# A change to a kernel

A Trainium2 kernel in raw Bass. Each change is traced through the code before it is run; then its result is given, and at the end why.

## The inputs

From the reference program:

~~~python
D_MODEL = 2048
BATCH = 1
SEQ = 256
DEPTH = 1
ATT_HEAD_DIM = 128
ATT_HEADS = D_MODEL // ATT_HEAD_DIM
ATT_KV_HEADS = ATT_HEADS // 4
ATT_GROUP = ATT_HEADS // ATT_KV_HEADS
WINDOW = 128
BLOCK = 128
ROPE_THETA = 10000.0
RWKV_HEAD_DIM = 64
RWKV_HEADS = D_MODEL // RWKV_HEAD_DIM
RWKV_DIM = RWKV_HEADS * RWKV_HEAD_DIM
DECAY_LORA = max(32, int(round(1.8 * D_MODEL ** 0.5 / 32)) * 32)
ICLR_LORA = max(32, int(round(1.8 * D_MODEL ** 0.5 / 32)) * 32)
GATE_LORA = max(32, int(round(0.6 * D_MODEL ** 0.8 / 32)) * 32)
D_FF = 4 * D_MODEL
NORM_EPS = 1e-6
GN_EPS = 64e-5
MASK_VALUE = -1e30
Q_COLS = ATT_HEADS * ATT_HEAD_DIM
KV_COLS = ATT_KV_HEADS * ATT_HEAD_DIM
SHIFT_SIZES = [RWKV_DIM, RWKV_DIM, RWKV_DIM, DECAY_LORA, DECAY_LORA, ICLR_LORA, ICLR_LORA, GATE_LORA]
SHIFT_COLS = sum(SHIFT_SIZES)
IN_SIZES = [Q_COLS, KV_COLS, KV_COLS, SHIFT_COLS, D_MODEL, D_MODEL]
IN_COLS = sum(IN_SIZES)
kernel_name = 'hybrid_swa_rwkv7_sandwich_block'
def setup_inputs(seed: int = 0) -> dict:
    key = jax.random.key(seed)
    ks = jax.random.split(key, 26)
    f32 = jnp.float32
    nrm = lambda k, shape, scale: scale * jax.random.normal(k, shape, f32)
    gain = lambda k: 1.0 + 0.05 * jax.random.normal(k, (DEPTH, D_MODEL), f32)
    return {
        'x': jax.random.normal(ks[0], (BATCH, SEQ, D_MODEL), f32),
        'norm_pre_mix': gain(ks[1]),
        'w_in': nrm(ks[2], (DEPTH, D_MODEL, IN_COLS), D_MODEL ** -0.5),
        'mu_shift': jax.random.uniform(ks[3], (DEPTH, SHIFT_COLS), f32),
        'attn_sink': nrm(ks[4], (DEPTH, ATT_HEADS), 0.5),
        'w0_fwd': jax.random.uniform(ks[5], (DEPTH, RWKV_DIM), f32, -4.0, 0.5),
        'w_up_fwd': nrm(ks[6], (DEPTH, DECAY_LORA, RWKV_DIM), 0.1),
        'w0_bwd': jax.random.uniform(ks[7], (DEPTH, RWKV_DIM), f32, -4.0, 0.5),
        'w_up_bwd': nrm(ks[8], (DEPTH, DECAY_LORA, RWKV_DIM), 0.1),
        'a0_fwd': nrm(ks[9], (DEPTH, RWKV_DIM), 0.1),
        'a_up_fwd': nrm(ks[10], (DEPTH, ICLR_LORA, RWKV_DIM), 0.1),
        'a0_bwd': nrm(ks[11], (DEPTH, RWKV_DIM), 0.1),
        'a_up_bwd': nrm(ks[12], (DEPTH, ICLR_LORA, RWKV_DIM), 0.1),
        'g_up': nrm(ks[13], (DEPTH, GATE_LORA, RWKV_DIM), GATE_LORA ** -0.5),
        'k_k': 0.85 + nrm(ks[14], (DEPTH, RWKV_DIM), 0.05),
        'k_a': 1.0 + nrm(ks[15], (DEPTH, RWKV_DIM), 0.05),
        'r_k': nrm(ks[16], (DEPTH, RWKV_DIM), 0.1),
        'ln_x_gain': gain(ks[17]),
        'ln_x_bias': nrm(ks[18], (DEPTH, RWKV_DIM), 0.01),
        'w_out': nrm(ks[19], (DEPTH, D_MODEL, D_MODEL), D_MODEL ** -0.5),
        'norm_post_mix': gain(ks[20]),
        'norm_pre_ffn': gain(ks[21]),
        'w_ffn_up': nrm(ks[22], (DEPTH, D_MODEL, D_FF), D_MODEL ** -0.5),
        'w_ffn_down': nrm(ks[23], (DEPTH, D_FF, D_MODEL), D_FF ** -0.5),
        'norm_post_ffn': gain(ks[24]),
    }
def setup_inputs(seed=0):
    import zlib
    import numpy as np
    out = dict(_drawn_inputs(seed))
    spreads = {}
    factors = {'attn_sink': 8.0, 'a0_fwd': 2.713, 'a0_bwd': 2.847, 'k_k': 3.049, 'ln_x_bias': 8.0}
    for name, (base, spread) in spreads.items():
        noise = np.random.default_rng([zlib.crc32(name.encode()), seed]).standard_normal(out[name].shape)
        drawn = base * np.exp(spread * noise) if base else spread * noise
        out[name] = __import__('jax').numpy.asarray(drawn.astype(out[name].dtype))
    for name, factor in factors.items():
        out[name] = (out[name] * factor).astype(out[name].dtype)
    return out
~~~

## The kernel

This version passes the check below. Parts that the changes do not touch are left out, as marked.

~~~python
from contextlib import ExitStack
import numpy as np
import concourse.bass as bass
from concourse import mybir
D = 2048
T = 256
P = 128
KT = D // P
HD = 128
KVH = 4
GRP = 4
PAIRS = D // P
# ... lines 13 to 17 left out
DECAY_E = float(np.exp(-0.5))
P0SCALE = 2.0 ** 56
LV = 7
Q0, K0, V0 = 0, D, D + 512
SH0 = D + 1024
R0, RK0, RV0 = SH0, SH0 + D, SH0 + 2 * D
# ... lines 24 to 30 stand in the diff
PARAMS_A = ["mu_shift", "w0_fwd", "w0_bwd", "a0_fwd", "a0_bwd"]
PARAMS_B = ["k_k", "k_a", "r_k", "ln_x_gain", "ln_x_bias", "norm_pre_mix", "norm_pre_ffn"]
class Sig:
    def __init__(self, sem, per=1, base=0):
        self.sem, self.per, self.base = sem, per, base
    def n(self, count):
        return self.base + count
    def at(self, i, k=None):
        return self.base + self.per * i + (self.per if k is None else k)
    def before(self, i):
        return self.base + self.per * i
def constants():
    c = np.zeros((P, C_END), np.float32)
    s, t = np.arange(P)[:, None], np.arange(P)[None, :]
    c[:, C_ID:C_ID + P] = s == t
    c[:, C_GM:C_GM + 128] = s < t
    c[:, C_GM + 128:C_GM + 256] = s <= t
    c[:, C_GM + 256:C_GM + 384] = s > t
    c[:, C_GM + 384:C_GM + 512] = s >= t
    lm = np.zeros((P, LV, 2, P), np.float16)
    for l in range(LV):
# ... lines 52 to 54 left out
        bwd = sib & (t // m % 2 == 0) & (s // m % 2 == 1)
        if l == 0:
            lm[:, 0, 0], lm[:, 0, 1] = bwd + np.eye(P), fwd + np.eye(P)
# ... lines 58 to 64 stand in the diff
    a = np.zeros((P, CA_END), np.float32)
    pos = np.arange(T, dtype=np.float32)
    inv = (np.float32(10000.0) ** (-np.arange(0, HD, 2, dtype=np.float32) / np.float32(HD))).astype(np.float32)
    ang = (pos[None, :] * inv[:, None]).astype(np.float32)
    a[:, CA_COS:CA_COS + T] = np.concatenate([np.cos(ang), np.cos(ang)], 0)
    a[:, CA_SIN:CA_SIN + T] = np.concatenate([-np.sin(ang), np.sin(ang)], 0)
    j = np.arange(T)[None, :]
    for qb in range(2):
        q = np.arange(P)[:, None] + qb * P
        a[:, CA_MASK + qb * T:CA_MASK + (qb + 1) * T] = np.where(np.abs(j - q) <= 128, 0.0, -1e30)
    return c, a, lm
def block_kernel(nc, I, cst_d, csa_d, lm_d, out_d):
# ... lines 77 to 80 left out
    with ctx:
# ... lines 82 to 90 left out
        cst = sb("cst", [P, C_END])
        lmk = sb("lmk", [P, LV, 2, P], mybir.dt.float16)
        pA = sb("pA", [P, 112])
        pB = sb("pB", [P, 112])
        small = sb("small", [P, 64])
        cells = sb("cells", [P, 8])
# ... lines 97 to 103 stand in the diff
        lact = sb("lact", [P, 4, T], stack=mixers)
        gact = sb("gact", [P, 2, T], stack=mixers)
        muL = sb("muL", [P, 6], stack=mixers)
# ... lines 107 to 128 left out
        Dm = sb("Dm", [P, 2, 4, P], f32r, stack=rw)
# ... lines 130 to 132 left out
        def inverse_of(d, q):
            return DT[:, 1 - d, q, :]
# ... lines 135 to 140 left out
        sh = sb("sh", [P, 3, T], stack=rw)
        nb = sb("nb", [P, 3, T], stack=rw)
        gt = sb("gt", [P, T], stack=rw)
        gup = sb("gup", [P, T], stack=rw)
        upw = sb("upw", [P, 4, P], stack=rw)
        upg = sb("upg", [P, 2, P], stack=rw)
        AR = [sb(f"AR{d}", [P, 2, T], stack=rw) for d in range(2)]
# ... lines 148 to 158 left out
        rk = sb("rk", [P, T], stack=rw)
        rep = sb("rep", [P, 2, P], stack=rw)
        Vt = sb("Vt", [P, 2, P], stack=rw)
# ... lines 162 to 168 left out
        ysb = sb("ysb", [P, T], stack=rw)
        yc = sb("yc", [P, T], stack=rw)
        ysq = sb("ysq", [P, T], stack=rw)
        bon = sb("bon", [P, T], stack=rw)
# ... lines 173 to 188 left out
        for name, per in dict(
            ld_x=1, ld_c=1, ld_c2=1, ld_p=1, n_sq=8, n_st=2, n_pow=1, x_n=2, x_tp=1, x_hi=1, x_lo=1, prm_ms=1,
            prm_tp=1, prm_ev=1, exp_ms=1,
            k_r1=1, k_r=1, v_tp=1, v_tok=1, q_r1=4, q_r=4, sc=4, sc_m=4, mx=4, mx2=4, neg=4,
            ex=4, esink=4, den=4, rden=4, prn=4, p_tp=4, p_T=4, pv=4, o_ev=4,
# ... lines 194 to 202 stand in the diff
        ).items():
            s[name] = sig(name, per)
        CHARGED = [w_lo, d_evac] + [s[n] for n in (
            "k_r1", "q_r1", "k_r", "q_r", "v_tp", "sc", "sc_m", "esink", "p_tp", "p_T", "o_ev", "ga_m", "lg", "y5", "due", "dum",
            "ye", "rese", "y1", "ym", "y3", "sme", "asc", "kbtp", "gate_t", "shifted", "up_sq", "up_re", "dn", "dn_acc", "o_cp")]
        for x in CHARGED:
            x.base = 1
# ... lines 210 to 215 stand in the diff
                return 16 * (u_static // 3 + 1)
            return 16 * ((u_static - U_GA) // 4 + 1) + (16 * U_GA // 3 if u_static % 4 < 3 else 0)
        block = ctx.enter_context(nc.Block())
        @block.sync
        def _(sp):
            def load(u_static, u_count, src, n=P, style="B"):
# ... lines 222 to 228 left out
                sp.dma_start(dst, src).then_inc(raw_full[slot].sem, 16)
# ... lines 230 to 235 left out
            sp.dma_start(cst[:], cst_d).then_inc(s["ld_c"].sem, 16)
# ... lines 237 to 279 left out
            def pair_ups(i):
                if not isinstance(i, int) or i > 0:
                    sp.wait_ge(s["lg"].sem, s["lg"].before(i))
                for j, name in enumerate(("w_up_fwd", "w_up_bwd", "a_up_fwd", "a_up_bwd")):
                    sp.dma_start(upw[0:DL, j, :], I[name][0][:, bass.ds(P * i, P)]).then_inc(s["up_ld"].sem, 16)
                sp.dma_start(upg[:], I["g_up"][0][:, bass.ds(P * i, P)].rearrange("(k p) c -> p k c", p=P)).then_inc(s["up_ld"].sem, 16)
# ... lines 286 to 315 left out
        def _(act):
            A = nc.scalar
            def cut_hi(u_static, u, half=None):
                if half == 1:
                    A.activation(whi[:, u_static % 2, 1024:], raw[:, u_static % 4, 1024:], ACT.Copy).then_inc(w_hi.sem, 1)
# ... lines 321 to 326 left out
                if half is None:
                    A.activation(whi[:, u_static % 2, :], raw[:, slot, :], ACT.Copy).then_inc(w_hi.sem, 1)
# ... lines 329 to 342 left out
            def cut_attention(u_static, i=0):
# ... lines 344 to 347 left out
                A.activation(whi[:, u_static % 2, :], raw[:, slot, :], ACT.Copy).then_inc(w_hi.sem, 1)
            def evacuate(j, g, u_static, u):
                act.wait_ge(w_used.sem, w_used.n(u + 1))
                bank = PB[u_static % 2]
                if j == 1:
                    act.wait_ge(s["v_tp"].sem, s["v_tp"].before(g))
                    A.activation(vf[:], bank[:, 0:T], ACT.Copy).then_inc(d_evac.sem, 1)
                    return
                if j == 0:
                    act.wait_ge(s["q_r1"].sem, s["q_r1"].before(g))
# ... lines 358 to 362 left out
                A.activation(tokA[64:P, 1, :], bank[0:64, 0:T], ACT.Copy).then_inc(d_evac.sem, 1)
# ... lines 364 to 368 left out
            def turned(g, h):
                act.wait_ge(s["p_tp"].sem, s["p_tp"].at(g, h + 1))
                A.activation(prT[:].rearrange("p a b -> p (a b)"), PB[5][:, :], ACT.Copy).then_inc(s["p_T"].sem, 1)
# ... lines 372 to 375 left out
            def exponentials(g, h):
                act.wait_ge(s["neg"].sem, s["neg"].at(g, h + 1))
                act.wait_ge(s["p_tp"].sem, s["p_tp"].at(g, h - 1) if h >= 2 else s["p_tp"].before(g))
# ... lines 379 to 383 left out
            def step(j, g, hg, u_static, i=0):
# ... lines 385 to 395 left out
                if j == 2 and g is not None:
                    act.wait_ge(s["v_tp"].sem, s["v_tp"].at(g))
                    A.activation(vtok[:].rearrange("p a b -> p (a b)"), PB[2][:, 0:T], ACT.Copy).then_inc(s["v_tok"].sem, 1)
# ... lines 399 to 423 left out
            for j in range(6):
# ... lines 425 to 431 left out
                A.activation(raw4[0:n, 0, 1:T + 1], PB[u % 2][0:n, 0:T], ACT.Copy).then_inc(d_evac.sem, 1)
# ... lines 433 to 436 left out
                elif j >= 4:
                    A.activation(gact[:, j - 4, :], gact[:, j - 4, :], ACT.Tanh, scale=0.5).then_inc(s["lo_act"].sem, 1)
            def dense(j, i):
                u = U_RW + j
                act.wait_ge(w_used.sem, w_used.n(4 * i + u + 1))
                if j < 3:
                    act.wait_ge(s["shifted"].sem, s["shifted"].before(i))
                else:
                    act.wait_ge(s["gate_t"].sem, s["gate_t"].before(i))
                slot = (1, 0, 2, 3)[j]
                A.activation(raw4[:, slot, 1:T + 1], PB[u % 2][:, 0:T], ACT.Copy).then_inc(d_evac.sem, 1)
            def cut_pair(j, i, half=None):
                if i is not None:
                    cut_hi(U_RW + j + 2, 4 * i + U_RW + j + 2, half)
            def decays(n):
                act.wait_ge(s["kbtp"].sem, s["kbtp"].before(n))
# ... lines 453 to 456 left out
                x.then_inc(s["tws"].sem, 1)
            def decays_exp(n):
                act.wait_ge(s["tws"].sem, s["tws"].at(n))
                for d in range(2):
                    A.activation(dec[d][:], tw[d][:], ACT.Exp, scale=-0.5 * DECAY_E, bias=-0.5 * DECAY_E).then_inc(s["decs"].sem, 1)
            def rates(n):
# ... lines 463 to 466 left out
                x.then_inc(s["tas"].sem, 1)
            def squares(n):
                act.wait_ge(s["shifted"].sem, s["shifted"].at(n))
                A.activation(sq, sh[:, 1, :], ACT.Square, scale=pB[:, bass.ds(n, 1)]).then_inc(s["sqd"].sem, 1)
            def key_parts(n):
                A.activation(kA[:], sh[:, 1, :], ACT.Copy, scale=der[:, bass.ds(64 + n, 1)])
                A.activation(kB[:], sh[:, 1, :], ACT.Copy, scale=der[:, bass.ds(80 + n, 1)]).then_inc(s["kAB"].sem, 1)
                A.activation(rk[:], sh[:, 0, :], ACT.Copy, scale=pB[:, bass.ds(32 + n, 1)]).then_inc(s["rkd"].sem, 1)
# ... lines 475 to 490 stand in the diff
                    for d in range(2):
                        nn = 2 * (l - 1) + d + 1
                        if l < LV - 1:
                            if l == 1:
                                w("dt0", d + 1)
# ... lines 496 to 498 left out
                            A.activation(in_blocks(TS[d][:].rearrange("p a b -> p (a b)"), l), woven(DT, l, 2 * d, 2).bitcast(f32), ACT.Copy)\
                                .then_inc(s["tse"].sem, 1)
                        w("wmm", nn)
                        A.activation(W[d][:].rearrange("p a b -> p (a b)"), PB[4 - d][:, 0:T], ACT.Copy).then_inc(s["wev"].sem, 1)
# ... lines 503 to 507 left out
                A.activation(KB[:].rearrange("p a b -> p (a b)"), PB[3][:, :], ACT.Copy).then_inc(s["kbs2"].sem, 1)
                if d1 is not None:
                    dense(3, d1)
                for c in range(2):
                    w("rhsm", c + 1)
                    A.activation(rhs[:].rearrange("p a b -> p (a b)"), PB[4][:, 0:T], ACT.Copy).then_inc(s["rhsc"].sem, 1)
# ... lines 514 to 516 left out
                    A.activation(U[:, c, :, :].rearrange("p a b -> p (a b)"), PB[5][:, 0:T], ACT.Copy).then_inc(s["ue"].sem, 1)
                    if c == 0:
                        if n is not None:
                            decays_exp(n)
                        cut_pair(3, d1, 0)
# ... lines 522 to 524 left out
                        cut_pair(3, d1, 1)
                        if n is not None:
                            key_parts(n)
                        if d2 is not None:
                            dense(0, d2)
                    else:
                        cut_pair(0, d2, 0)
# ... lines 532 to 542 stand in the diff
                A.activation(yc[:], yc[:], ACT.Identity, scale=pB[:, bass.ds(48 + i, 1)],
                             bias=pB[:, bass.ds(64 + i, 1)]).then_inc(s["y2"].sem, 1)
            for j in range(4):
                dense(j, 0)
                cut_pair(j, 0)
            decays(0)
            decays_exp(0)
            rates(0)
# ... lines 551 to 557 stand in the diff
            with act.Fori(0, PAIRS - 2, 1) as i:
                pair(i, i + 1, i + 1, i + 2)
            pair(PAIRS - 2, PAIRS - 1, PAIRS - 1, None)
# ... lines 561 to 563 left out
            for k in range(KT):
                A.activation(xT[:, k, 0, :], mrg[:, k, :], ACT.Copy).then_inc(s["mg_hi"].sem, 1)
# ... lines 566 to 579 left out
            def sumsq(src, norm, col):
                act.wait_ge(s["n_sq"].sem, s["n_sq"].before(norm))
# ... lines 582 to 590 left out
            def chunk(i, last):
                for j in range(16):
                    u = U_FF + j
                    if j < 8:
                        act.wait_ge(w_used.sem, w_used.n(16 * i + u + 1))
                        act.wait_ge(s["up_sq"].sem, s["up_sq"].at(i, j - 1) if j else s["up_sq"].before(i))
# ... lines 597 to 599 left out
                    if j < 8:
                        act.wait_ge(s["up_sq"].sem, s["up_sq"].at(i, j + 1))
                        if j == 0:
                            act.wait_ge(s["dn"].sem, s["dn"].before(i))
                        A.activation(ft[:, j, 0, :], fs[:, j % 2, :], ACT.Copy).then_inc(s["up_hi"].sem, 1)
# ... lines 605 to 610 left out
        def _(dve):
# ... lines 612 to 635 left out
            def diagonals(norm, col, name):
                dve.wait_ge(s["n_pow"].sem, s["n_pow"].at(norm))
                for b in range(2):
                    V.tensor_scalar(diag[:, b, :], ident, small[:, col + 12 + b:col + 13 + b], None, ALU.mult).then_inc(s[name].sem, 1)
            def lo_parts(hi, lo, banks, col):
                for k in range(KT):
                    if k % 2 == 0:
                        dve.wait_ge(s[hi].sem, k + 2)
                    V.scalar_tensor_tensor(xT[:, k, 1, :], banks[(k // 2) % 4][:, T * (k % 2):T * (k % 2) + T], pB[:, col + k:col + k + 1],
                                           xT[:, k, 0, :].bitcast(f32), ALU.mult, ALU.subtract).then_inc(s[lo].sem, 1)
# ... lines 646 to 652 left out
            def rotate(j, g):
# ... lines 654 to 656 left out
                if j == 0:
                    dve.wait_ge(s["q_r"].sem, s["q_r"].before(g))
# ... lines 659 to 664 left out
                if j == 0:
                    dve.wait_ge(s["sc"].sem, s["sc"].before(g))
# ... lines 667 to 674 left out
            def maxima(g, h):
                dve.wait_ge(s["sc"].sem, s["sc"].at(g, h + 1))
                dve.wait_ge(s["esink"].sem, s["esink"].at(g, h) if h else s["esink"].before(g))
# ... lines 678 to 737 left out
            for d in range(2):
                V.tensor_copy(G[:, 0, d, :, :], ident.unsqueeze(1).to_broadcast([P, 4, P])).then_inc(s["drv"].sem, 1)
# ... lines 740 to 748 left out
            for j in range(6):
# ... lines 750 to 755 left out
                V.scalar_tensor_tensor(nb[0:n, 1, :], nb[0:n, 0, :], 0.5, raw4[0:n, 0, 1:T + 1], ALU.mult, ALU.subtract).then_inc(s["lo_df"].sem, 1)
# ... lines 757 to 760 left out
            V.tensor_scalar(gact[:], gact[:], 0.5, 0.5, ALU.mult, ALU.add).then_inc(s["lo_fin"].sem, 1)
            def cut_pair(j, i, half=None):
                if i is not None:
                    cut_lo(U_RW + j + 2, 4 * i + U_RW + j + 2, half)
            blocks = lambda t: t.rearrange("p (a b) -> p a b", a=2)
            r, k, v = sh[:, 0, :], sh[:, 1, :], sh[:, 2, :]
            inc = lambda x, name: x.then_inc(s[name].sem, 1)
            class Prep:
                def __init__(self, n):
                    self.n = n
# ... lines 771 to 780 stand in the diff
                    w("sh_df")
                    for c in (1, 0, 2):
                        x = V.scalar_tensor_tensor(sh[:, c, :], nb[:, c, :], col(pA, 16 * c), raw4[:, c, 1:T + 1], ALU.mult, ALU.add)
                    inc(x, "shifted")
# ... lines 785 to 795 left out
                def products(self, d):
                    w = self.w
                    w("decs", d + 1)
                    for tb in range(2):
                        src = dec[d][:, P * tb:P * tb + P]
                        if d == 0:
                            x = V.tensor_tensor_scan(Pd[0][:, tb, 1:P + 1], src, zero[:], P0SCALE, ALU.mult, ALU.add)
                        else:
                            x = V.tensor_tensor_scan(Pd[1][:, tb, 0:P][:, ::-1], src[:, ::-1], zero[:], P0SCALE, ALU.mult, ALU.add)
                    inc(x, "scan")
# ... lines 806 to 818 left out
                def inverse(self, d):
                    incl = Pd[d][:, :, 1:P + 1] if d == 0 else Pd[d][:, :, 0:P]
                    self.w("scan", d + 1)
                    inc(V.reciprocal(blocks(dec[d][:]), incl), "inv")
                def hats(self, d):
                    w = self.w
                    w("tt", d + 1)
                    w("inv", d + 1)
                    inc(V.scalar_tensor_tensor(bh[d][:], ta[d][:], -0.5, dec[d][:], ALU.mult, ALU.mult), "bhs")
                    w("km2", d + 1)
                    w("kbs")
                    inc(V.tensor_tensor(kh[d][:], km[d][:], dec[d][:], ALU.mult), "khs")
            class Gram:
                def __init__(self, n):
                    self.n = n
# ... lines 834 to 861 stand in the diff
                def spread(self):
                    self.w("vpow")
                    for tb in range(2):
                        x = V.tensor_copy(rep[:, tb, :].rearrange("p (h f) -> p h f", h=2),
                                          st[:, 4 + 2 * tb:6 + 2 * tb].unsqueeze(2).to_broadcast([P, 2, 64]))
                    inc(x, "vrep")
# ... lines 868 to 874 stand in the diff
                    w("bonv")
                    inc(V.tensor_tensor(yc[:], yc[:], bon[:], ALU.add), "y3")
                def gate(self):
                    w = self.w
                    w("y3")
                    w("gg")
                    inc(V.tensor_tensor(yc[:], yc[:], gt[:], ALU.mult), "y4")
                def merge(self):
# ... lines 883 to 885 left out
                    inc(V.tensor_tensor(m, m, yc[:], ALU.add), "y5")
            def pair(i, n, d1, d2):
                w = lambda name, k=None: dve.wait_ge(s[name].sem, s[name].at(i, k))
                nx = Prep(n) if n is not None else None
                cut_pair(1, d1, 0)
                for l in range(1, LV):
                    for d in range(2):
# ... lines 893 to 898 left out
                        if l < LV - 1:
                            w("ddm", nn)
                            half = woven(Dm, l, 2 * d, 2)
                            inc(V.tensor_tensor(half, half.bitcast(f32), in_blocks(PB[5 if d == 0 else 2][:, 0:T], l), ALU.add), "dup")
                        if l == 1 and d == 0:
# ... lines 904 to 922 stand in the diff
                    if c == 0:
                        if nx:
                            nx.keys()
                        cut_pair(3, d1, 0)
                        w("smm")
                        for d in range(2):
                            x = V.scalar_tensor_tensor(Sm[:, d, :], PB[6][:, P * d:P * d + P], pl[:, d:d + 1], cst[:, C_SM:C_SM + P], ALU.mult, ALU.mult)
                        inc(x, "sme")
                        if nx:
# ... lines 932 to 945 stand in the diff
                    tail.add_bonus()
                    tail.gate()
# ... lines 948 to 977 stand in the diff
            p0.products(0)
            p0.products(1)
            p0.modified()
            for d in range(2):
                p0.inverse(d)
                p0.hats(d)
            g0 = Gram(0)
            g0.lasts()
            for m in range(8):
# ... lines 987 to 993 stand in the diff
            pair(PAIRS - 1, None, None, None)
            dve.wait_ge(s["y5"].sem, s["y5"].n(16))
            for k in range(KT):
                dve.wait_ge(s["mg_hi"].sem, s["mg_hi"].n(k + 1))
                V.tensor_tensor(xT[:, k, 1, :], mrg[:, k, :], xT[:, k, 0, :].bitcast(f32), ALU.subtract).then_inc(s["mg_lo"].sem, 1)
# ... lines 999 to 1023 left out
            def chunk(i, last):
                for j in range(16):
# ... lines 1026 to 1028 left out
                    if j < 8:
# ... lines 1030 to 1033 left out
                        V.tensor_tensor(ft[:, j, 1, :], fs[:, j % 2, :], ft[:, j, 0, :].bitcast(f32), ALU.subtract).then_inc(s["up_lo"].sem, 1)
# ... lines 1035 to 1051 left out
        def _(pool):
# ... lines 1053 to 1060 left out
            def prep(n):
# ... lines 1062 to 1066 left out
                pool.wait_ge(s["asc"].sem, s["asc"].before(n))
# ... lines 1068 to 1071 left out
                for d in range(2):
                    Gp.tensor_tensor(blocks(AR[d][:, 0, :]), blocks(kk[:]), excl[d], ALU.mult).then_inc(s["ar"].sem, 1)
                w("km2", 2)
                w("ss")
                Gp.tensor_tensor(nb[:, 1, :], km[0][:], km[1][:], ALU.add).then_inc(s["kbs"].sem, 1)
                w("kbs")
                w("rkd")
                Gp.tensor_tensor(rk[:], rk[:], nb[:, 1, :], ALU.mult).then_inc(s["t2"].sem, 1)
            def pair(i, n):
                w = lambda name, k=None: pool.wait_ge(s[name].sem, s[name].at(i, k))
                def level(l, c):
                    Gp.tensor_tensor(in_blocks(CT[c][:].rearrange("p a b -> p (a b)"), l), woven(G[:, 0, :, :, :], l, 2 * c, 2),
                                     in_blocks(lmk[:, l, :, :].rearrange("p a b -> p (a b)"), l), ALU.mult).then_inc(s["ctm"].sem, 1)
                for d in range(2):
                    w("gmask", 4 * d + 4)
                    pool.wait_ge(s["dum"].sem, s["dum"].before(i))
                    Gp.tensor_tensor(DT[:, :, 2 * d:2 * d + 2, :], G[:, 0, :, 2 * d:2 * d + 2, :],
                                     lmk[:, 0, :, :].unsqueeze(2).to_broadcast([P, 2, 2, P]), ALU.mult).then_inc(s["dt0"].sem, 1)
                    level(1, d)
                for l in range(2, LV):
# ... lines 1092 to 1094 left out
                    if l == 2:
                        pool.wait_ge(s["ym"].sem, s["ym"].before(i))
# ... lines 1097 to 1099 left out
                        x.then_inc(s["asc"].sem, 1)
                    if l == 3:
                        w("gate_t")
                        Gp.tensor_tensor(gt[:], gt[:], gup[:], ALU.mult).then_inc(s["gg"].sem, 1)
                        w("gg", 1)
                        Gp.tensor_tensor(gt[:], gt[:], gup[:], ALU.add).then_inc(s["gg"].sem, 1)
# ... lines 1106 to 1108 left out
                Gp.tensor_tensor(st[:, 4:8], st[:, 0:4], epsh[:, 0:4], ALU.pow).then_inc(s["vpow"].sem, 1)
# ... lines 1110 to 1116 left out
        def _(pe):
            M = nc.tensor.matmul
            def unit_b(u_static, u, k0=0, k1=KT):
                if k0 == 0:
                    pe.wait_ge(w_lo.sem, w_lo.n(u + 1))
                bank = PB[u_static % 2]
# ... lines 1123 to 1146 left out
            for q in range(3):
                nc.tensor.transpose(PB[7][:, P * q:P * q + P], prow[:, q, :], ident).then_inc(s["prm_tp"].sem, 1)
            def token_tiles(src, banks, ready, free, done, u_static, u):
                products = lambda k2: (pe.wait_ge(s[free].sem, 2 * k2 + 2), unit_b(u_static, u, 2 * k2, 2 * k2 + 2))
# ... lines 1151 to 1164 left out
            def scores(g, h):
                pe.wait_ge(s["k_r"].sem, s["k_r"].at(g))
                pe.wait_ge(s["q_r"].sem, s["q_r"].at(g, h + 1))
                pe.wait_ge(s["sc_m"].sem, s["sc_m"].at(g, h - 1) if h >= 2 else s["sc_m"].before(g))
# ... lines 1169 to 1171 left out
            def turn(g, h):
                pe.wait_ge(s["prn"].sem, s["prn"].at(g, h + 1))
                pe.wait_ge(s["p_T"].sem, s["p_T"].at(g, h) if h else s["p_T"].before(g))
# ... lines 1175 to 1178 left out
            def weigh(g, h):
                pe.wait_ge(s["p_T"].sem, s["p_T"].at(g, h + 1))
                pe.wait_ge(s["v_tok"].sem, s["v_tok"].at(g))
                pe.wait_ge(s["o_ev"].sem, s["o_ev"].at(g, h) if h else s["o_ev"].before(g))
# ... lines 1183 to 1229 left out
            def dense(j, n, k0=0, k1=KT):
                if n is None:
                    return
                if k0 == 0:
                    pe.wait_ge(d_evac.sem, d_evac.n(4 * n + U_RW + j - 1))
                unit_b(U_RW + j, 4 * n + U_RW + j, k0, k1)
            inc = lambda x, name: x.then_inc(s[name].sem, 1)
            class Prep:
# ... lines 1238 to 1250 left out
                def squares(self):
                    self.w("sqd")
                    for tb in range(2):
                        x = M(PB[7][:, 2 * tb:2 * tb + 2], sq[:, P * tb:P * tb + P], hsel, start=True, stop=True)
                    inc(x, "ss")
                def norms(self):
                    self.w("rrep")
                    for tb in range(2):
                        x = M(PB[7][:, P * tb:P * tb + P], rep[:, tb, :], ident, start=True, stop=True)
                    inc(x, "rbc")
            class Gram:
                def __init__(self, n):
# ... lines 1263 to 1305 stand in the diff
                    if k < KT:
# ... lines 1307 to 1331 stand in the diff
                    for h in range(2):
                        x = M(in_blocks(PB[4 - d][:, P * h:P * h + P], l), CT[d][:, h, :], woven(Dm, l, 2 * d + h, 1), start=True, stop=True)
                    inc(x, "wmm")
                def blocks_d(l, d):
# ... lines 1336 to 1343 stand in the diff
                    bd, bt = (PB[5], PB[6]) if d == 0 else (PB[2], PB[7])
                    for h in range(2):
                        x = M(in_blocks(bt[:, P * h:P * h + P], l), W[d][:, h, :], woven(DT, l, 2 * d + h, 1), start=True, stop=True)
                    inc(x, "dtm")
                    if l < LV - 1:
                        w("tse", nn)
                        for h in range(2):
                            x = M(bd[:, P * h:P * h + P], TS[d][:, h, :], W[d][:, h, :], start=True, stop=True)
# ... lines 1352 to 1362 left out
                for d in range(2):
                    ts = slice(P * d, P * d + P)
# ... lines 1365 to 1371 left out
                for c in range(2):
# ... lines 1373 to 1417 left out
                    dense(c, d2, *cuts[3])
                    if c == 0:
                        if nx:
                            nx.squares()
                        w("due", c + 1)
                        w("kbs2")
                        for d in range(2):
                            o = PB[6][:, P * d:P * d + P]
                            M(o, KB[:, 2 * d, :], Vt[:, d, :], start=True, stop=False)
                            x = M(o, KB[:, 2 * d + 1, :], U[:, 0, 2 * d:2 * d + 2, :].rearrange("p a b -> p (a b)"), start=False, stop=True)
                        inc(x, "smm")
# ... lines 1429 to 1476 stand in the diff
            pe.wait_ge(s["lo_sh"].sem, s["lo_sh"].n(6))
# ... lines 1478 to 1494 stand in the diff
            pair(PAIRS - 1, None, None, None)
            pe.wait_ge(s["mg_lo"].sem, s["mg_lo"].n(16))
            with pe.Fori(0, 2, 1) as i:
# ... lines 1498 to 1507 left out
            def ffn_chunk(i, first_unit):
                for j in range(first_unit, 8):
                    pe.wait_ge(s["up_re"].sem, s["up_re"].at(i, j - 1) if j >= 2 else s["up_re"].before(i))
                    unit_b(U_FF + j, 16 * i + U_FF + j)
                for j in range(8):
                    n, kc = j // 2, j % 2
                    pe.wait_ge(s["up_lo"].sem, s["up_lo"].at(i, 4 * kc + 4))
                    if kc == 0:
                        pe.wait_ge(s["dn_acc"].sem, s["dn_acc"].at(i, n - 2) if n >= 3 else s["dn_acc"].before(i))
# ... lines 1517 to 1542 left out
~~~

## The check

Each version is built for the chip and then run in the instruction-level simulator with its race detector on. The run must end, and the outputs must be finite and agree with the reference within bounds. A version can fail by a data race, a semaphore race, a deadlock, NaN or inf, wrong values, a read of memory that it has not written, or a refusal by the build. The simulator fills memory that was never written with NaN and refuses most reads of bytes that still belong to an earlier tile.

## Change 1, to the kernel above

~~~diff
--- before.py
+++ after.py
@@ -24,7 +24,7 @@
 LO0 = SH0 + 3 * D
 GA0 = LO0 + 4 * DL + GL
 GR0 = GA0 + D
-C_ID, C_GM, C_MEAN, C_HALF, C_SEL = 0, 128, 640, 768, 896
+C_ID, C_GM, C_CENT, C_HALF, C_SEL = 0, 128, 640, 768, 896
 C_SM = C_SEL + 2
 C_END = C_SM + P
 CA_COS, CA_SIN, CA_MASK, CA_END = 0, 256, 512, 1024
@@ -58,7 +58,7 @@
         else:
             lm[:, l] = (fwd + bwd)[:, None, :]
     same = (s // 64) == (t // 64)
-    c[:, C_MEAN:C_MEAN + P] = same / 64.0
+    c[:, C_CENT:C_CENT + P] = np.eye(P) - same / 64.0
     c[:, C_HALF:C_HALF + P] = same * 0.5
     c[:, C_SM:C_SM + P] = same / P0SCALE
     c[:, C_SEL:C_SEL + 2] = (s // 64) == np.arange(2)[None, :]
@@ -97,7 +97,7 @@
         epsh = sb("epsh", [P, 4])
         diag = sb("diag", [P, 2, P])
         ident = cst[:, C_ID:C_ID + P]
-        ones_mean, ones_half, hsel = cst[:, C_MEAN:C_MEAN + P], cst[:, C_HALF:C_HALF + P], cst[:, C_SEL:C_SEL + 2]
+        centred, ones_half, hsel = cst[:, C_CENT:C_CENT + P], cst[:, C_HALF:C_HALF + P], cst[:, C_SEL:C_SEL + 2]
         PB = [ctx.enter_context(nc.psum_tensor(f"bank{b}", [P, 512], f32)) for b in range(8)]
         mixers = ExitStack()
         mrg = sb("mrg", [P, KT, T], stack=mixers)
@@ -194,9 +194,9 @@
             ga_m=4, lo_nb=1, lo_df=1, lo_sh=1, lo_act=1, lo_fin=1, drv=1, zr=1,
             up_ld=1, sh_nb=1, sh_df=1, shifted=1, gate_t=1, sqd=1, ss=1, ssm=1, rs=1, rrep=1, rbc=1, nkk=1, gg=2,
             kAB=1, rkd=1, lw=1, la=1, lg=1, tws=1, decs=2, tas=1, gups=1, scan=2, inv=2, ar=2, tt=2, bhs=2, km1=2, km2=2,
-            khs=2, kbs=1, t2=1, vtp=1, vts=1, gram=8, gmask=8, dt0=2, d0p=2, d0=2, ctm=12, wmm=12, wev=12,
+            khs=2, kbs=1, t2=1, vtp=1, vts=1, gram=4, gmask=8, dt0=2, d0p=2, d0=2, ctm=12, wmm=12, wev=12,
             ddm=10, dtm=12, tse=10, dup=10, dtup=12, kbtp=1, kbs2=1, rhsm=2, rhsc=2, um=2, ue=2, resm=2, rese=2, dum=2, due=2,
-            smm=1, sme=1, ym=1, ye=1, mean=1, ycs=1, ysqs=1, var=1, vars=1, vpow=1, vrep=1, vbc=1, bonm=1, bonv=1, asc=1, plc=1,
+            smm=1, sme=1, ym=1, ye=1, ysqs=1, var=1, vars=1, vpow=1, vrep=1, vbc=1, bonm=1, bonv=1, asc=1, plc=1,
             y1=1, y2=1, y3=1, y4=1, y5=1,
             mg_hi=1, mg_lo=1, om=1, o_cp=1, ld_h=1, ld_g=1, m_h=1,
             h_n=2, h_tp=1, h_hi=1, h_lo=1, up_re=8, up_sq=8, up_hi=8, up_lo=8, dn=4, dn_acc=4, f_n=1, f_o=1, ld_g2=1, done=1, acc0=1,
@@ -210,6 +210,7 @@
         U_ATT, U_GA, U_LO, U_RW = 0, 24, 40, 46
         U_OUT = U_RW + 4 * PAIRS
         U_FF = U_OUT + 16
+        EARLY = 6
         FCH = 8
         def raw_count(u_static):
             if u_static < U_GA:
@@ -475,16 +476,17 @@
             def values(n):
                 act.wait_ge(s["ym"].sem, s["ym"].before(n))
                 act.wait_ge(s["vtp"].sem, s["vtp"].at(n))
-                A.activation(Vt[:].rearrange("p a b -> p (a b)"), PB[5][:, 0:T], ACT.Copy).then_inc(s["vts"].sem, 1)
+                A.activation(Vt[:].rearrange("p a b -> p (a b)"), PB[2][:, T:2 * T], ACT.Copy).then_inc(s["vts"].sem, 1)
             def pair(i, n, d1, d2):
                 w = lambda name, k=None: act.wait_ge(s[name].sem, s[name].at(i, k))
                 act.wait_ge(s["y5"].sem, s["y5"].before(i))
                 w("lg")
-                A.activation(gup[:], PB[4][:, 0:T], ACT.Copy).then_inc(s["gups"].sem, 1)
+                w("bonv")
+                A.activation(gup[:], PB[2][:, 0:T], ACT.Copy).then_inc(s["gups"].sem, 1)
                 A.activation(gt[:], raw4[:, 3, 1:T + 1], ACT.Tanh, scale=0.5).then_inc(s["gate_t"].sem, 1)
                 for d in range(2):
                     w("d0p", d + 1)
-                    A.activation(Dm[:, :, 2 * d:2 * d + 2, :], PB[5 + d][:, :].rearrange("p (d h c) -> p d h c", d=2, h=2), ACT.Copy)\
+                    A.activation(Dm[:, :, 2 * d:2 * d + 2, :], PB[4 - d][:, :].rearrange("p (d h c) -> p d h c", d=2, h=2), ACT.Copy)\
                         .then_inc(s["d0"].sem, 1)
                     cut_pair(1, d1, d)
                 for l in range(1, LV):
@@ -532,11 +534,10 @@
                         cut_pair(0, d2, 1)
                 act.wait_ge(s["y3"].sem, s["y3"].before(i))
                 w("ym")
+                A.activation(ysq[:], PB[2][:, 0:T], ACT.Square).then_inc(s["ysqs"].sem, 1)
                 A.activation(ysb[:], PB[2][:, 0:T], ACT.Copy).then_inc(s["ye"].sem, 1)
                 if n is not None:
                     values(n)
-                w("ycs")
-                A.activation(ysq[:], yc[:], ACT.Square).then_inc(s["ysqs"].sem, 1)
                 if d2 is not None:
                     dense(1, d2)
                 w("y1")
@@ -551,7 +552,7 @@
             squares(0)
             key_parts(0)
             act.wait_ge(s["vtp"].sem, s["vtp"].at(0))
-            A.activation(Vt[:].rearrange("p a b -> p (a b)"), PB[5][:, 0:T], ACT.Copy).then_inc(s["vts"].sem, 1)
+            A.activation(Vt[:].rearrange("p a b -> p (a b)"), PB[2][:, T:2 * T], ACT.Copy).then_inc(s["vts"].sem, 1)
             dense(0, 1)
             cut_pair(0, 1)
             dense(1, 1)
@@ -771,10 +772,11 @@
                     self.w = lambda name, k=None: dve.wait_ge(s[name].sem, s[name].at(n, k))
                     self.col = lambda t, c: t[:, bass.ds(c + n, 1)]
                 def neighbours(self):
-                    n, w = self.n, self.w
+                    n = self.n
                     dve.wait_ge(d_evac.sem, d_evac.n(U_RW + 3 + 4 * n))
                     inc(V.tensor_tensor(nb[:], raw4[:, 0:3, 0:T], raw4[:, 0:3, 2:T + 2], ALU.add), "sh_nb")
-                    w("sh_nb")
+                def differences(self):
+                    self.w("sh_nb")
                     inc(V.scalar_tensor_tensor(nb[:], nb[:], 0.5, raw4[:, 0:3, 1:T + 1], ALU.mult, ALU.subtract), "sh_df")
                 def shift(self):
                     w, col = self.w, self.col
@@ -834,28 +836,27 @@
                     self.w = lambda name, k=None: dve.wait_ge(s[name].sem, s[name].at(n, k))
                 def keep(self, m):
                     tb, d, h = m // 4, m // 2 % 2, m % 2
-                    self.w("gram", m + 1)
+                    bank = PB[3 + 2 * d + h]
+                    if m == 0:
+                        dve.wait_ge(s["ym"].sem, s["ym"].before(self.n))
+                    self.w("gram", m // 2 + 1)
                     V.memset(cells[0:1, m:m + 1], 0.0)
                     mask = cst[:, C_GM + 256 * d:C_GM + 256 * d + 256].bitcast(i32).rearrange("p (b c) -> p b c", b=2)\
                         .unsqueeze(1).to_broadcast([P, 2, 2, P])
                     inc(V.copy_predicated(G[:, :, 1 - d, 2 * tb + h, :].rearrange("p (a b) c -> p a b c", a=2), mask,
-                                          PB[3 - h][:, :].rearrange("p (a b c) -> p a b c", a=2, b=2)), "gmask")
+                                          bank[:, :].rearrange("p (a b c) -> p a b c", a=2, b=2)), "gmask")
                 def lasts(self):
                     V.tensor_copy(pl[:, 0:1], Pd[0][:, 0, P:P + 1])
                     inc(V.tensor_copy(pl[:, 1:2], Pd[1][:, 1, 0:1]), "plc")
                 def bonus(self):
                     dve.wait_ge(s["y3"].sem, s["y3"].before(self.n))
                     self.w("bonm")
-                    inc(V.tensor_tensor(bon[:], PB[6][:, 0:T], v, ALU.mult), "bonv")
+                    inc(V.tensor_tensor(bon[:], PB[2][:, T:2 * T], v, ALU.mult), "bonv")
             class Tail:
                 def __init__(self, i):
                     self.i = i
                     self.w = lambda name, k=None: dve.wait_ge(s[name].sem, s[name].at(i, k))
                     self.col = lambda t, c: t[:, bass.ds(c + i, 1)]
-                def centre(self):
-                    self.w("ye")
-                    self.w("mean")
-                    inc(V.tensor_tensor(yc[:], ysb[:], PB[7][:, 0:T], ALU.subtract), "ycs")
                 def variance(self):
                     self.w("var")
                     inc(V.tensor_scalar(st[:, 0:4], PB[7][:, 0:4], 1.0 / 64, GN_EPS, ALU.mult, ALU.add), "vars")
@@ -868,7 +869,8 @@
                 def scale(self):
                     w = self.w
                     w("vbc")
-                    inc(V.tensor_tensor(yc[:], yc[:], PB[7][:, 0:T], ALU.mult), "y1")
+                    w("ye")
+                    inc(V.tensor_tensor(yc[:], ysb[:], PB[7][:, 0:T], ALU.mult), "y1")
                 def add_bonus(self):
                     w = self.w
                     w("y2")
@@ -904,19 +906,24 @@
                             cut_pair(1, d1, 1)
                         if l in (4, 5) and d == 1:
                             cut_pair(2, d1, l - 4)
+                        if nx and l == 4 and d == 0:
+                            nx.neighbours()
+                        if nx and l == 5 and d == 0:
+                            nx.differences()
+                if nx:
+                    nx.shift()
                 for c in range(2):
-                    if nx and c == 0:
-                        nx.neighbours()
-                    elif nx:
-                        nx.inverse(0)
+                    if nx and c == 1:
+                        nx.inverse(1)
                     w("ue", c + 1)
                     w("resm", c + 1)
                     inc(V.scalar_tensor_tensor(rhs[:].rearrange("p a b -> p (a b)"), U[:, c, :, :].rearrange("p a b -> p (a b)"), -2.0,
                                                PB[4][:, 0:T], ALU.mult, ALU.add), "rese")
                     if nx and c == 0:
-                        nx.shift()
+                        nx.products(0)
+                        nx.products(1)
                     elif nx:
-                        nx.inverse(1)
+                        nx.hats(0)
                     w("dum", c + 1)
                     u2 = U[:, c, :, :].rearrange("p a b -> p (a b)")
                     inc(V.tensor_tensor(u2, PB[5][:, T:2 * T], u2, ALU.add), "due")
@@ -932,14 +939,10 @@
                             nx.norm()
                         cut_pair(3, d1, 1)
                         if nx:
-                            nx.products(0)
-                            nx.products(1)
+                            nx.inverse(0)
                             nx.modified()
-                if nx:
-                    nx.hats(0)
                 tail = Tail(i)
                 if nx is None:
-                    tail.centre()
                     tail.variance()
                     tail.spread()
                     tail.scale()
@@ -948,30 +951,30 @@
                     tail.merge()
                     return
                 gram = Gram(n)
+                nx.hats(1)
                 cut_pair(0, d2, 0)
-                nx.hats(1)
+                cut_pair(0, d2, 1)
                 gram.keep(0)
-                tail.centre()
                 gram.keep(1)
                 tail.variance()
                 gram.keep(2)
+                gram.keep(3)
                 gram.lasts()
                 tail.spread()
-                gram.keep(3)
-                cut_pair(0, d2, 1)
                 gram.keep(4)
+                gram.keep(5)
                 tail.scale()
-                gram.keep(5)
+                gram.keep(6)
+                gram.bonus()
+                gram.keep(7)
                 tail.add_bonus()
-                gram.bonus()
                 tail.gate()
-                gram.keep(6)
                 tail.merge()
-                gram.keep(7)
             for j in range(4):
                 cut_pair(j, 0)
             p0 = Prep(0)
             p0.neighbours()
+            p0.differences()
             p0.shift()
             p0.keys()
             p0.norm()
@@ -987,7 +990,7 @@
                 g0.keep(m)
                 if m == 3:
                     g0.bonus()
-            cut_pair(0, 1)
+                    cut_pair(0, 1)
             with dve.Fori(0, PAIRS - 2, 1) as i:
                 pair(i, i + 1, i + 1, i + 2)
             pair(PAIRS - 2, PAIRS - 1, PAIRS - 1, None)
@@ -1263,43 +1266,46 @@
                     self.n = n
                     self.w = lambda name, k=None: pe.wait_ge(s[name].sem, s[name].at(n, k))
                 def values(self):
-                    pe.wait_ge(s["due"].sem, s["due"].before(self.n))
                     self.w("shifted")
+                    self.w("tws")
                     for tb in range(2):
-                        x = nc.tensor.transpose(PB[5][:, P * tb:P * tb + P], sh[:, 2, P * tb:P * tb + P], ident)
+                        x = M(PB[2][:, T + P * tb:T + P * tb + P], sh[:, 2, P * tb:P * tb + P], centred, start=True, stop=True)
                     inc(x, "vtp")
                 def gate(self):
-                    pe.wait_ge(s["rese"].sem, s["rese"].before(self.n))
+                    self.w("vts")
                     for q in range(2):
-                        x = M(PB[4][:, 0:T], upg[:, q, :], gact[:, q, :], start=q == 0, stop=q == 1)
+                        x = M(PB[2][:, 0:T], upg[:, q, :], gact[:, q, :], start=q == 0, stop=q == 1)
                     inc(x, "lg")
-                def gram(self, m):
+                def heads(self, g):
                     w = self.w
-                    tb, d, h = m // 4, m // 2 % 2, m % 2
-                    if tb == 0 and h == 0:
+                    tb, d = g // 2, g % 2
+                    if tb == 0:
                         w("khs", d + 1)
                         w("bhs", d + 1)
                         w("ar", d + 1)
-                    if m >= 2:
-                        w("gmask", m - 1)
-                    elif m == 0:
-                        w("tas")
+                        if d == 0:
+                            w("tas")
+                            pe.wait_ge(s["rese"].sem, s["rese"].before(self.n))
+                        else:
+                            pe.wait_ge(s["due"].sem, s["due"].before(self.n))
+                            pe.wait_ge(s["sme"].sem, s["sme"].before(self.n))
                     else:
-                        w("tws")
-                        pe.wait_ge(s["ye"].sem, s["ye"].before(self.n))
-                    hp, ts = slice(64 * h, 64 * h + 64), slice(P * tb, P * tb + P)
+                        w("gmask", 2 * d + 2)
+                    ts = slice(P * tb, P * tb + P)
                     for a, src in enumerate((bh[d], kh[d])):
-                        x = M(PB[3 - h][:, T * a:T * a + T], src[hp, ts], AR[d][hp, :, ts], start=True, stop=True)
+                        for h in range(2):
+                            hp = slice(64 * h, 64 * h + 64)
+                            x = M(PB[3 + 2 * d + h][:, T * a:T * a + T], src[hp, ts], AR[d][hp, :, ts], start=True, stop=True)
                     inc(x, "gram")
                 def bonus(self):
                     self.w("t2")
-                    pe.wait_ge(s["sme"].sem, s["sme"].before(self.n))
-                    x = M(PB[6][:, 0:T], ones_half, rk[:], start=True, stop=True)
+                    self.w("vts")
+                    x = M(PB[2][:, T:2 * T], ones_half, rk[:], start=True, stop=True)
                     inc(x, "bonm")
             def pair(i, n, d1, d2):
                 w = lambda name, k=None: pe.wait_ge(s[name].sem, s[name].at(i, k))
                 nx = Prep(n) if n is not None else None
-                at = [0]
+                at = [EARLY]
                 def filler(count):
                     k = at[0]
                     at[0] = k + count
@@ -1307,25 +1313,19 @@
                         dense(2, d1, k, min(k + count, KT))
                     if k + count > KT:
                         dense(3, d1, max(k - KT, 0), k + count - KT)
-                filler(3)
                 for d in range(2):
                     w("dt0", d + 1)
+                    w("gmask", 6)
+                    for q in range(4):
+                        x = nc.tensor.transpose(PB[4 - d][:, P * q:P * q + P], inverse_of(q // 2, 2 * d + q % 2).bitcast(f32), ident)
+                    inc(x, "d0p")
                     if d == 0:
-                        w("vts")
-                    else:
-                        w("bonv")
-                    for q in range(4):
-                        x = nc.tensor.transpose(PB[5 + d][:, P * q:P * q + P], inverse_of(q // 2, 2 * d + q % 2).bitcast(f32), ident)
-                    inc(x, "d0p")
-                    filler(4 if d == 0 else 2)
+                        filler(3)
                 def blocks_w(l, d):
                     nn = 2 * (l - 1) + d + 1
                     w("ctm", nn)
                     if l == 1:
                         w("d0", d + 1)
-                        if d == 0:
-                            w("gups")
-                            w("gmask", 8)
                     else:
                         w("dup", nn - 2)
                         w("wev", nn - 2)
@@ -1336,8 +1336,10 @@
                     nn = 2 * (l - 1) + d + 1
                     w("wev", nn)
                     if l == 1:
-                        w("d0", 2)
-                        if d == 1:
+                        if d == 0:
+                            w("gmask", 8)
+                        else:
+                            w("gups")
                             pe.wait_ge(s["y1"].sem, s["y1"].before(i))
                     else:
                         w("dtup", nn - 2)
@@ -1429,48 +1431,42 @@
                         dense(c, d2, 12, KT)
                         if nx:
                             nx.norms()
-                    else:
-                        w("due", 2)
                 gram = Gram(n) if n is not None else None
                 if gram:
+                    gram.heads(0)
                     gram.values()
-                    nx.w("tws")
+                w("due", 2)
                 for tb in range(2):
                     ts = slice(P * tb, P * tb + P)
                     d2nd = 1 if tb == 0 else 0
                     M(PB[2][:, ts], Sm[:, d2nd, :], AS[:, d2nd, 1, :], start=True, stop=False, skip_group_check=True)
-                    for h in range(2):
-                        hp, q = slice(64 * h, 64 * h + 64), 2 * tb + h
-                        for d in range(2):
-                            c = tb if d == 0 else 1 - tb
+                    for d in range(2):
+                        c = tb if d == 0 else 1 - tb
+                        for h in range(2):
+                            hp, q = slice(64 * h, 64 * h + 64), 2 * tb + h
                             M(PB[2][hp, ts], Vt[:, tb, hp], gram_of(d, q, 3), start=False, stop=False, skip_group_check=True)
+                        for h in range(2):
+                            hp, q = slice(64 * h, 64 * h + 64), 2 * tb + h
                             x = M(PB[2][hp, ts], U[:, c, 2 * d + h, :], gram_of(d, q, 1), start=False, stop=d == 1, skip_group_check=True)
                 inc(x, "ym")
                 if gram:
-                    gram.gate()
-                    gram.gram(0)
+                    gram.heads(1)
                     nx.w("nkk")
-                w("ye")
-                x = M(PB[7][:, 0:T], ones_mean, ysb[:], start=True, stop=True)
-                inc(x, "mean")
-                if gram:
-                    gram.gram(1)
-                    gram.gram(2)
                 w("ysqs")
                 for tb in range(2):
                     x = M(PB[7][:, 2 * tb:2 * tb + 2], ysq[:, P * tb:P * tb + P], hsel, start=True, stop=True)
                 inc(x, "var")
                 if gram:
-                    gram.gram(3)
-                    gram.gram(4)
+                    dense(2, d2, 0, EARLY // 2)
+                    gram.gate()
+                    gram.heads(2)
                     gram.bonus()
+                    gram.heads(3)
                 w("vrep")
                 for tb in range(2):
                     x = M(PB[7][:, P * tb:P * tb + P], rep[:, tb, :], ident, start=True, stop=True)
                 inc(x, "vbc")
-                if gram:
-                    for m in range(5, 8):
-                        gram.gram(m)
+                dense(2, d2, EARLY // 2, EARLY)
             for j in range(4):
                 dense(j, 0)
             pe.wait_ge(s["lo_fin"].sem, s["lo_fin"].n(1))
@@ -1478,17 +1474,19 @@
             p0 = Prep(0)
             p0.lora_w()
             p0.lora_a()
+            dense(0, 1)
             p0.squares()
             p0.norms()
+            dense(1, 1)
             g0 = Gram(0)
             g0.values()
+            g0.heads(0)
+            g0.heads(1)
             g0.gate()
-            for m in range(8):
-                g0.gram(m)
-                if m == 3:
-                    g0.bonus()
-            for j in range(2):
-                dense(j, 1)
+            g0.bonus()
+            g0.heads(2)
+            g0.heads(3)
+            dense(2, 1, 0, EARLY)
             with pe.Fori(0, PAIRS - 2, 1) as i:
                 pair(i, i + 1, i + 1, i + 2)
             pair(PAIRS - 2, PAIRS - 1, PAIRS - 1, None)
~~~

### Trace

1. Hunks in order.
- Constants: `C_MEAN` becomes `C_CENT`, holding `np.eye(P) - same / 64.0`. The alias `ones_mean` becomes `centred`.
- Semaphores: `gram` goes from per=8 to per=4; `mean` and `ycs` go. `EARLY = 6` is added.
- ACT: `Vt` is read from `PB[2][:, T:2 * T]`. `gup` is read from `PB[2][:, 0:T]` after `w("bonv")`. `Dm` is read from `PB[4 - d]`. `ysq` is squared straight from `PB[2][:, 0:T]`.
- DVE Prep: `differences` is split from `neighbours`.
- DVE Gram: `keep` reads bank 3+2d+h and waits on `gram` m//2+1. `bonus` reads `PB[2][:, T:2*T]`.
- DVE Tail: `centre` goes; `scale` reads `ysb`.
- DVE pair: `neighbours`, `differences`, `shift`, `products`, `inverse` and `hats` move earlier. The tail sequence is reordered. In the prologue, `cut_pair(0, 1)` moves to m == 3.
- PE Gram: `values` is a matmul with `centred`, `heads(g)` replaces `gram(m)`, and `gate` and `bonus` use bank 2.
- PE pair: filler starts at 6, the transposes use banks 4 and 3, `ym` matmuls are reordered, and `dense(2, d2, ...)` runs early.
- PE prologue: reordered.

2. Is centring V the same arithmetic? `M(PB[2]..., sh[:, 2, ts], centred)` gives v.T times (I - same/64), which is V by token with each 64-wide head mean removed. The printed `ym` and `smm` products use `Vt`, `U` and `Sm` linearly in the value column, so y comes out centred if the hidden initial state is zero. The bonus still multiplies the raw `v`, and it is added after the norm. `ysq` squares the centred bank, and `scale` computes `ysb * PB[7]`. The value of y1 matches the old one. The operands are legal too: TensorE reads SBUF and writes PSUM, and VectorE's `scale` has just one PSUM input.

3. `gram` counts. `heads(g)` increments once, for g = 0..3. `keep(m)` waits for m//2+1: m=0,1 wait for 1; m=2,3 for 2; m=6,7 for 4. Banks: g=0 and g=2 (d=0) write 3 and 4, g=1 and g=3 (d=1) write 5 and 6, and `keep` reads 3+2d+h. g=2 waits for `gmask` 2 (m=0,1 read), and g=3 for `gmask` 4. The two row halves, h=0 and h=1, go to different banks; the Trainium skill's PSUM page says that different row tiles cannot access the same bank at the same time. Counts and banks agree.

4. Bank 2 through a pair's tail. `values` writes T:2T after `w("tws")`; then the `ym` group writes 0:T. Each `start=True` clears written bits in the whole bank, not data. The `values` result is complete and is only read, so it survives. ACT reads 0:T twice (`ysqs`, `ye`), then T:2T (`vts`). `gate` and `bonus` both wait for `vts`, which ACT's FIFO queue places after both earlier reads. DVE's `bonv` read precedes ACT's `gup` read through the new `w("bonv")`, and PE's `blocks_d` with l=1, d=1 waits for `gups`. Nothing overlaps in the bank.

5. Prologue, with numbers. PE issues `values`, `heads(0)`, `heads(1)`, `gate`, `bonus`, then `heads(2)` and `heads(3)`. DVE runs `keep(0..3)` with `gram` at 1 and 2, then `g0.bonus()`, whose `bonm` comes ahead of `heads(2)` on PE. Its other wait is `s["y3"].before(0)`. `y3` is in `CHARGED`, so base is 1 and the value waited for is 1, the initial charge that the lists imply. `dense(0, 1)` and `dense(1, 1)` use units U_RW+4 and U_RW+5, cut by `cut_pair(2, 0)` and `cut_pair(3, 0)` beforehand. `dense(2, 1, 0, EARLY)` uses U_RW+6, cut by `cut_pair(0, 1)` at m == 3. The prologue completes.

6. Filler. The old start issued 3+4+2 = 9 k-steps before level 1; the new one has 6 already done plus 3, again 9. The later calls are unchanged, so the total is kept. `neighbours` at l == 4, d == 0 waits for `d_evac.n(U_RW + 3 + 4 * n)`, the evacuation of dense(2, n). The ACT line that issues this evacuation is left out, so its place cannot be fixed from the print.

7. `products` before `due`, c = 0. They wait for `decs`, which ACT raises in `decays_exp(n)` right after `ue` 1. PE's printed wait for `due` 1 comes after `nx.squares()`. The `lora_w` call is among left-out lines; no printed line closes a cycle here.

8. First pair, i=0, n=1, DVE tail. The new order is `nx.hats(1)`, both `cut_pair` halves, `keep(0)`, `keep(1)`, `variance`, `keep(2)`, `keep(3)`, `lasts`, `spread`, `keep(4)`, `keep(5)`, `scale`, `keep(6)`, `gram.bonus()`, `keep(7)`, `tail.add_bonus()`. Does `bonus` still find its wait met? Its first line is `dve.wait_ge(s["y3"].sem, s["y3"].before(self.n))`, where `self.n` is 1. With per=1 and base=1, `before(1)` is 2.

9. Who raises `y3`? The printed increment is `inc(V.tensor_tensor(yc[:], yc[:], bon[:], ALU.add), "y3")` in `Tail.add_bonus`, once per pair. The prologue runs no tail, so at pair 0 the semaphore holds its charge of 1. It reaches 2 only through `add_bonus` of pair 0. Cross-check of the charge: `gate` waits for `w("y3")`, that is `at(0)` = 1+1 = 2, right after `add_bonus(0)`. So the count before `add_bonus(0)` is 1, and `before(1)` means exactly that add.

10. Could another engine bring it to 2? ACT only waits on it (`y3.before(i)`, 1 for i=0), and no printed Pool or PE line increments it. In the old order `tail.add_bonus()` stood directly before `gram.bonus()`, which made this wait immediate. It protects `bon`: `bonus(1)` overwrites the buffer that `add_bonus(0)` still has to read. In the new order the wait precedes its only source on the same in-order DVE stream. DVE never reaches `keep(7)` or `add_bonus`.

11. Does the stream get that far? `keep(6)` needs `gram` 4 from `heads(3)`, which needs `gmask` 4, given by `keep(3)`. `scale` needs `vbc` after `vrep`, and DVE has done `spread` by then. `bonm` comes before `heads(3)` on PE. So the printed waits lead to the `y3` wait. ACT then sits at `w("bonv")` of pair 1, and PE at the first wait that needs DVE or ACT.

12. Weighing. The `y3` wait fails on every schedule in the first pair. The only looser spot is the hidden evacuation for `neighbours`; a fault there would also be a wait without end. The algebra, `gram` counts and bank 2 sharing hold. The forecast is a deadlock: DVE waits at `gram.bonus()` for `y3` = 2 while the increment stands behind it in its own queue.

Verdict before the run: it deadlocks (chance of passing: 3 in 100).

### Result

The version deadlocked.

~~~text
DeadlockException: Deadlock detected!
simulate(): machine quiescent with 5 timeline(s) still parked — deadlock:
  Core 0: DVE waits for an instruction of its own.
  The program has branches, so an instruction said to be still to come may never run.
  Core 0: DVE is stuck at I-2792 (EventSemaphore, just before kernel.py:854): y3 (Sem224) is 1 and must be >= 2. DVE I-2799 (TensorTensor, kernel.py:878) would add 1, but comes 5 instructions after this wait, on the same engine; 2 more instructions would add to it.
  Core 0: ACT is stuck at I-1043 (RegisterAlu, just before kernel.py:485): y5 (Sem226) is 1 and must be >= 2. DVE I-2804 (TensorTensor, kernel.py:888) would add 1, but comes 9 instructions after I-2792, where DVE is stuck; 2 more instructions would add to it.
  Core 0: PL is stuck at I-3515 (EventSemaphore, just before kernel.py:1091): gmask (Sem186) is 15 and must be >= 16. DVE I-2756 (CopyPredicated, kernel.py:846) adds 1 on each pass of its loop, and DVE is stuck in that loop at I-2792; 15 more instructions would add to it.
  Core 0: SP is stuck at I-8361 (FusedRegOps, just before kernel.py:230): w_lo (Sem105) is 58 and must be >= 59. DVE I-2547 (TensorTensor, kernel.py:618) adds 1 on each pass of its loop, and DVE is stuck in that loop at I-2792; 44 more instructions would add to it.
  Core 0: PE is stuck at I-5588 (EventSemaphore, just before kernel.py:1320): dt0 (Sem187) is 3 and must be >= 4. PL I-3510 (TensorTensor, kernel.py:1091) adds 1 on each pass of its loop, and PL is stuck in that loop at I-3515; 3 more instructions would add to it.
~~~

## Trying a fix

Steps 8 to 10 found it: DVE I-2792, at line 854, needs `y3` 2 but sees 1; its add, I-2799, stands later on DVE. ACT, PL, SP and PE follow. `gram.bonus()` must come after `tail.add_bonus()`, keeping the wait that protects `bon`.

~~~diff
--- before.py
+++ after.py
@@ -966,7 +966,7 @@
                 tail.scale()
                 gram.keep(6)
-                gram.bonus()
                 gram.keep(7)
                 tail.add_bonus()
+                gram.bonus()
                 tail.gate()
                 tail.merge()
~~~

`add_bonus(0)` now raises `y3` to 2 before `bonus(1)` asks for it, and `keep(7)` needs only `gram` 4 from `heads(3)`, which does not wait for `bonv`. ACT asks for `bonv` only in the next pair, after `y5`. No count changes. The first pair got past `neighbours`, so the left-out evacuation is in time there. The risk left is a race or wrong value in later pairs that the stop hid. Chance of passing: 85 in 100.

The patched version passed the check.

The run confirms the cause and that nothing hid behind it in the simulator; the patched version was not run on a chip. The patch cures the fault: the `y3` wait keeps guarding `bon`, and no order is added beyond the one that wait already asked for. It gives up only the place of the bonus product between `keep(6)` and `keep(7)`. Another order that meets the same wait is `tail.add_bonus()` moved up to stand between `keep(6)` and `gram.bonus()`; it was not run.

## Why change 1 failed

The deciding rule is that a wait holds back everything after it on its engine. The message shows it, and the Trainium skill's PSUM page calls the VectorE queue strict FIFO. Before the change the same wait line was safe because `tail.add_bonus()` stood directly before `gram.bonus()`. A chip (not run) would hang too, since nothing else printed raises `y3`.

The trace in hindsight. Steps 8 to 10 decided the case, and their counts recompute.

Step 11 is false in two places. "ACT then sits at `w("bonv")` of pair 1": ACT stops earlier, at `y5.before(1)` = 2. "PE at the first wait that needs DVE or ACT": PE stops at `dt0` 4, which Pool raises; Pool waits for `gmask` 16.

Step 2 assumed a zero initial state, and steps 6 and 7 met left-out lines. The patched version keeps the centring, the bank 2 sharing and the early `neighbours` and `products`, so in the simulator those doubts close.

To carry over. When calls are reordered within one engine's stream, compute each wait's value with the index its object holds (here `n` = i + 1), and check that the increment which reaches it does not stand later on that same engine.
